# A change to a kernel

A Trainium2 kernel in Tile. Each change is traced through the code before it is run; then its result is given, and at the end why.

## The inputs

From the reference program:

~~~python
D_MODEL = 1024
BATCH = 1
SEQ = 256
DEPTH = 2
GRID_W = 64
CTX_LEN = 256
MIX_WIDTH = D_MODEL
F_WIDTH = D_MODEL // 4
F_GROUPS = 4
F_GROUP_DIM = F_WIDTH // F_GROUPS
ATT_WIDTH = D_MODEL // 2
ATT_HEADS = 4
V_DIM = ATT_WIDTH // ATT_HEADS
QK_DIM = V_DIM // 2
ATT_SCALE = QK_DIM ** -0.5
Q_BLOCK = 128
ROPE_HALF = QK_DIM // 2
ROPE_FREQS = ROPE_HALF // 2
ROPE_BASE = 10000.0
LRU_WIDTH = D_MODEL // 4
LRU_BLOCKS = 4
LRU_BLOCK_DIM = LRU_WIDTH // LRU_BLOCKS
LRU_C = 8.0
CONV_W = 4
CONV_LEFT = (CONV_W - 1) // 2
Q_OFF = F_WIDTH
K_OFF = Q_OFF + ATT_HEADS * 2 * QK_DIM
V_OFF = K_OFF + ATT_HEADS * 2 * QK_DIM
Y_OFF = V_OFF + ATT_WIDTH
R_OFF = Y_OFF + LRU_WIDTH
IN_WIDTH = R_OFF + LRU_WIDTH
N_GROUPS = 4
EXPERTS_PER_GROUP = 8
N_EXPERTS = N_GROUPS * EXPERTS_PER_GROUP
TOP_K = 2
D_EXPERT = D_MODEL // 2
MOE_BLOCK = 256
N_MOD = 6
EPS = 1e-6
kernel_name = 'hybrid_fourier_diffattn_rglru_hmoe_dit'
~~~

The reference program's inputs, by name, type and shape:

~~~text
x: float32 [1, 256, 1024]
c: float32 [1, 1024]
ctx: float32 [1, 256, 1024]
c_ctx: float32 [1024]
w_mod: float32 [2, 1024, 6144]
b_mod: float32 [2, 6144]
norm1_g: float32 [2, 1024]
norm2_g: float32 [2, 1024]
w_in: float32 [2, 1024, 2304]
q_norm_g: float32 [2, 64]
k_norm_g: float32 [2, 64]
lambda_q1: float32 [2, 64]
lambda_k1: float32 [2, 64]
lambda_q2: float32 [2, 64]
lambda_k2: float32 [2, 64]
subln_g: float32 [2, 128]
conv_w: float32 [2, 4, 256]
conv_b: float32 [2, 256]
gate_a_w: float32 [2, 2, 4, 64, 64]
gate_a_b: float32 [2, 2, 256]
gate_x_w: float32 [2, 2, 4, 64, 64]
gate_x_b: float32 [2, 2, 256]
lru_lambda: float32 [2, 2, 256]
w_out: float32 [2, 1024, 1024]
w_group: float32 [2, 1024, 4]
b_group: float32 [2, 4]
w_router: float32 [2, 1024, 32]
b_router: float32 [2, 32]
w1: float32 [2, 32, 1024, 512]
w3: float32 [2, 32, 1024, 512]
w2: float32 [2, 32, 512, 1024]
~~~

## The kernel

This version passes the check below. Parts that the changes do not touch are left out, as marked.

~~~python
# ... lines 1 to 5 stand in the diff
from concourse._compat import with_exitstack
FT = mybir.dt.float32
FR = mybir.dt.float32r
BF = mybir.dt.bfloat16
I32 = mybir.dt.int32
AF = mybir.ActivationFunctionType
OP = mybir.AluOpType
AX = mybir.AxisListType
ET = mybir.EngineType
D = 1024
LAYERS = 2
NE = 32
EPS = 1e-6
# ... lines 19 to 26 stand in the diff
def tile_backbone(
    ctx: ExitStack,
    tc: tile.TileContext,
    x: bass.AP,
    xc: bass.AP,
    w_mod: bass.AP,
    b_rows: bass.AP,
    norm2_g: bass.AP,
    w_in: bass.AP,
    qk_g: bass.AP,
    lamv: bass.AP,
    gates: bass.AP,
    w_out: bass.AP,
    w_gr: bass.AP,
# ... lines 41 to 43 left out
    w2: bass.AP,
    chan: bass.AP,
    const_a: bass.AP,
    const_b: bass.AP,
    out: bass.AP,
# ... lines 49 to 51 left out
):
    nc = tc.nc
    dbg = dbg or {}
    V, A, G, PE, SP = nc.vector, nc.scalar, nc.gpsimd, nc.tensor, nc.sync
    pp = ctx.enter_context(tc.tile_pool(name="persist", bufs=1))
    sp = ctx.enter_context(tc.tile_pool(name="slots", bufs=N_S))
# ... lines 58 to 64 stand in the diff
        return wp.tile([128, 512], dt, name="w", tag="w")
    def PS():
        return qp.tile([128, 512], FT, name="ps", tag="ps")
    def tiny(shape, tag, bufs=2, dt=FT):
        return tp.tile(shape, dt, name=tag, tag=tag, bufs=bufs)
    def f(ap):
        return ap.bitcast(FT)
    def v3(ap, b):
        return ap.rearrange("p (a b) -> p a b", b=b)
    def mm(o, l, r, start, stop):
        PE.matmul(o, l, r, start=start, stop=stop)
    def tap(name, ap):
        if name in dbg:
            G.dma_start(dbg[name], ap)
    xres = pp.tile([128, 4, D], FT, name="xres")
    ca = pp.tile([128, ENDA], FT, name="ca")
# ... lines 81 to 91 left out
    def rpow(o, a, n):
        G.tensor_tensor(out=o, in0=a, in1=negh[:, 0:n], op=OP.pow)
# ... lines 94 to 96 left out
    def issue(n):
        while state["issued"] < min(n, len(stream)):
            key, src, kk = stream[state["issued"]]
            t = S()
            dst = t[:, 0:2048].rearrange("p (k f) -> p k f", k=kk)
# ... lines 102 to 106 left out
        while key not in loaded:
# ... lines 108 to 111 left out
    def ahead(n):
        issue(min(state["used"] + n, state["lim"]))
    def kp(ap):
        return ap.rearrange("(k p) f -> p k f", p=128)
    def s_mod(l, n):
        for h in range(2):
            stream.append((("mod", l, n, h), kp(w_mod[l, h * 512:(h + 1) * 512, n * 512:(n + 1) * 512]), 4))
    def s_in(l, a, n, name, hs=(0, 1)):
        if n == 512:
            for h in hs:
                stream.append((("in", l, name, h), kp(w_in[l, h * 512:(h + 1) * 512, a:a + 512]), 4))
        else:
            stream.append((("in", l, name, 0), kp(w_in[l, :, a:a + n]), 8))
    def s_out(l):
        for c in range(2):
            cs = slice(c * 512, (c + 1) * 512)
            stream.append((("out", l, c, 0), [kp(w_out[l, 0:256, cs]), kp(w_out[l, 768:1024, cs])], 4))
            stream.append((("out", l, c, 1), kp(w_out[l, 256:768, cs]), 4))
    def s_exp(l, e):
        for h in range(2):
            stream.append((("w1", l, e, h), kp(w1[l, e, h * 512:(h + 1) * 512, :]), 4))
# ... lines 133 to 141 stand in the diff
    s_in(0, 0, 256, "f")
    s_mod(0, 3)
    s_mod(0, 1)
# ... lines 145 to 153 stand in the diff
        s_exp(0, e)
    first_1 = len(stream)
    s_in(1, 1792, 512, "ry")
# ... lines 157 to 162 stand in the diff
    ahead(9)
    lv = W()
    A.dma_start(lv[:, 0:512].rearrange("p (l v d) -> p l v d", l=2, v=4),
                lamv[None].to_broadcast([128, 2, 4, 64]))
    bm = pp.tile([128, 512], FT, name="bm")
    A.dma_start(bm, b_rows)
    ps = PS()
    PE.transpose(ps[:, 0:CV_END], ch[0:CV_END, :], ident[0:CV_END, 0:CV_END])
    V.tensor_copy(cv, ps[:, 0:CV_END])
    utri = pp.tile([128, 128], BF, name="utri")
    ones = pp.tile([128, 128], BF, name="ones")
    V.tensor_copy(utri, ca[:, UTRI:UTRI + 128])
    V.tensor_copy(ones, ca[:, ONES:ONES + 128])
# ... lines 176 to 178 left out
    cond = pp.tile([128, 8, 32], FT, name="cond")
# ... lines 180 to 185 left out
    def small_terms():
        V.tensor_scalar(hb, cvs(CV_GA, 16), 0.5, None, op0=OP.mult)
        la = tiny([128, 8], "la", 1)
        lb = tiny([128, 8], "lb", 1)
        lc = tiny([128, 8], "lc", 1)
        lam8 = cvs(CV_LAM, 8)
        V.tensor_scalar(la, lam8, -1.0, None, op0=OP.mult)
        V.tensor_tensor(out=lb, in0=la, in1=lam8, op=OP.min)
        A.activation(lb, lb, AF.Exp)
        V.tensor_scalar(lc, lb, 2.0, None, op0=OP.add)
        V.reciprocal(lc, lc)
        V.tensor_mul(lb, lb, lc)
        V.tensor_mul(lc, lb, lb)
        pol = tiny([128, 8], "pol", 1)
        V.tensor_scalar(pol, lc, 1.0 / 17, 1.0 / 15, op0=OP.mult, op1=OP.add)
        for m in (13, 11, 9, 7, 5, 3, 1):
            V.tensor_mul(pol, pol, lc)
            V.tensor_scalar(pol, pol, 1.0 / m, None, op0=OP.add)
        V.tensor_mul(pol, pol, lb)
        V.tensor_scalar(la, la, 0.0, 4.0, op0=OP.max, op1=OP.mult)
        V.scalar_tensor_tensor(sp4, pol, 8.0, la, op0=OP.mult, op1=OP.add)
        lvv = lv.rearrange("p (l m t d) -> p (l m) t d", l=2, m=2, t=2)
        lpr = W()
        lprv = lpr[:, 0:256].rearrange("p (a d) -> p a d", d=64)
        V.tensor_mul(lprv, lvv[:, :, 0, :], lvv[:, :, 1, :])
        ls = tiny([128, 4], "ls", 1)
        V.reduce_sum(ls, lprv, axis=AX.X)
        A.activation(ls, ls, AF.Exp)
        lam_init = [0.8 - 0.6 * math.exp(-0.3 * l) for l in range(LAYERS)]
        for l in range(LAYERS):
            V.tensor_sub(lam[:, l:l + 1], ls[:, 2 * l:2 * l + 1], ls[:, 2 * l + 1:2 * l + 2])
            V.tensor_scalar(lam[:, l:l + 1], lam[:, l:l + 1], lam_init[l], -1.0, op0=OP.add, op1=OP.mult)
            V.tensor_scalar(subg[:, l:l + 1], cvs(CV_SUB + l, 1), 1.0 - lam_init[l], None, op0=OP.mult)
# ... lines 219 to 225 stand in the diff
            mm(pb, self[:, col:col + 1].to_broadcast([128, 128]), e, j == 0, j == 1)
    def run(g, n=99):
        for _ in range(n):
            if next(g, run) is run:
# ... lines 230 to 242 stand in the diff
            e = W()
            A.copy(e, ps)
        else:
            e = W(FR), W(FR)
# ... lines 247 to 266 stand in the diff
        V.tensor_sub(e[1], acc, f(e[0]))
        yield
# ... lines 269 to 281 stand in the diff
                mm(pc[:, 2 * j:2 * j + 96], e[:, j * 128:(j + 1) * 128], ca[:, SELCOL:SELCOL + 96], True, True)
            yield
            which, h = n // 2, n % 2
            dst = ab1[l][:, which, h * 4:(h + 1) * 4, :]
            b = cvs(CV_BM + 16 * l + 8 * which + 4 * h, 4)
            V.tensor_tensor(out=dst, in0=pc[:, 0:8].rearrange("p (a c) -> p a c", c=2),
                            in1=b[:, :, None].to_broadcast([128, 4, 2]), op=OP.add)
            if which == 1:
                g1 = cvs(CV_N1 + 8 * l + 4 * h, 4)
# ... lines 291 to 344 stand in the diff
        return ss, rs
    def stats(tt, junk, ss, rs):
        A.activation(junk, xres[:, tt], AF.Square, accum_out=ss[:, tt:tt + 1])
        G.tensor_scalar(ss[:, tt:tt + 1], ss[:, tt:tt + 1], 1.0 / D, EPS, op0=OP.mult, op1=OP.add)
        rpow(rs[:, tt:tt + 1], ss[:, tt:tt + 1], 1)
    def norm1(l):
        xn = [S(), S()]
        ss, rs = rstd_of(4, "n1")
        for tt in range(4):
            o = xn[tt // 2][:, (tt % 2) * D:(tt % 2 + 1) * D]
            stats(tt, o, ss, rs)
            V.tensor_scalar(o, xres[:, tt], rs[:, tt:tt + 1], None, op0=OP.mult)
        return xn
    def xpose(xn, d):
        ps = PS()
        for tt in range(4):
            a = (tt % 2) * D + d * 128
            PE.transpose(ps[:, tt * 128:(tt + 1) * 128], xn[tt // 2][:, a:a + 128], ident)
        return ps
    def hmake(l, src, d, hh, hl):
        t = W()
        for c in range(2):
            cs = slice((1 - c) * 256, (2 - c) * 256)
            A.activation(t[:, cs], src[:, cs], AF.Identity, bias=ab1[l][:, 0, d, c:c + 1], scale=ab1[l][:, 1, d, c:c + 1])
        o = slice((d % 4) * 512, (d % 4 + 1) * 512)
        V.tensor_copy(hh[d // 4][:, o], t)
        V.tensor_sub(hl[d // 4][:, o], t, f(hh[d // 4][:, o]))
    def split(src, n=512):
# ... lines 373 to 376 left out
    def win(l, name, n, hh, hl, outs):
        per = 4 if n == 512 else 8
        t, ws = [None], {}
        def prep(k):
            if k in ws or k > 7:
                return
            if k % per == 0:
                t[0] = take(("in", l, name, k // per))
                ahead(LOOK_MIX)
            src = t[0][:, (k % per) * n:(k % per + 1) * n]
            if n == 512:
                ws[k] = split(src)
            else:
                w = W(FR)
                ws[k] = w[:, 0:n], w[:, n:2 * n]
                A.copy(ws[k][0], src)
                G.tensor_sub(ws[k][1], src, f(ws[k][0]))
        def step(k, part=None):
            prep(k)
            wh, wl = ws[k]
            a = hh[k // 4][:, (k % 4) * 512:(k % 4 + 1) * 512]
            b = hl[k // 4][:, (k % 4) * 512:(k % 4 + 1) * 512]
            for o, first, i, ts in outs[slice(*part) if part else slice(0, 4)]:
                cs = slice(i * 128, (i + 1) * 128)
                if first:
                    mm(o, wh[:, cs], a[:, ts], k == 0, False)
                    mm(o, wh[:, cs], b[:, ts], False, False)
                    mm(o, wl[:, cs], a[:, ts], False, k == 7)
                else:
                    mm(o, a[:, cs], wh[:, 0:n], k == 0, False)
                    mm(o, b[:, cs], wh[:, 0:n], False, False)
                    mm(o, a[:, cs], wl[:, 0:n], False, k == 7)
        step.prep = prep
        return step
    def mixer(l):
        last = l == LAYERS - 1
# ... lines 413 to 418 stand in the diff
        sg = cb[:, ENDB + 256:ENDB + 512].rearrange("p (i j d) -> p i j d", i=2, j=2)
        def rope_tables(i):
            for j in range(2):
                V.tensor_mul(cg[:, i, j], cb[:, COS + j * 64:COS + (j + 1) * 64], qkg[:, i])
                gsw = qkg[:, i].rearrange("p (h s e) -> p h s e", h=2, s=2)
                sn = cb[:, SIN + j * 64:SIN + (j + 1) * 64].rearrange("p (h s e) -> p h s e", h=2, s=2)
# ... lines 425 to 479 stand in the diff
            u = pr[h].rearrange("p (s t) -> p s t", s=2)
            o = xr[:, h * 512:(h + 1) * 512].rearrange("p (s t) -> p s t", s=2)
            cw = CV_CW + 8 * l + h
            V.tensor_scalar(o, u, cvs(cw + 2, 1), cvs(CV_CB + 2 * l + h, 1), op0=OP.mult, op1=OP.add)
# ... lines 484 to 498 stand in the diff
        def lru_load(h):
            gw = W()
            A.dma_start(gw.rearrange("p (g d o) -> p g d o", g=2, d=2), gates[l, h])
            lru[h] = S(), S(), gw
        def lru_gates(h, d):
            s1, s2, gw = lru[h]
# ... lines 505 to 507 left out
            pa, pi = PS(), PS()
            mm(pa, gw[:, d * 128:(d + 1) * 128], xh, True, True)
            mm(pi, gw[:, 256 + d * 128:256 + (d + 1) * 128], xh, True, True)
            yield
# ... lines 512 to 523 left out
        def lru_rest(h):
            s1, s2, _ = lru.pop(h)
# ... lines 526 to 528 left out
            yield
            fwd, bwd = s2[:, 0:512], s2[:, 512:1024]
            V.tensor_tensor_scan(fwd, s1[:, 0:512], s1[:, 1024:1536], 0.0, op0=OP.mult, op1=OP.add)
            for c0, first in ((512, 0.0), (768, bwd[:, 0:1])):
                c = slice(c0, c0 + 256)
                V.tensor_tensor_scan(s2[:, c][:, ::-1], s1[:, c][:, ::-1], s1[:, 1024 + c0:1280 + c0][:, ::-1], first,
                                     op0=OP.mult, op1=OP.add)
            yield
            t = s2[:, 1024:1536]
            V.tensor_add(t[:, tok], fwd[:, tok], bwd[:, tok])
            V.scalar_tensor_tensor(t[:, tok], yg[:, h * 512:(h + 1) * 512][:, tok], 0.5, t[:, tok], op0=OP.mult, op1=OP.mult)
            tap(f"rec{l}{h}", t)
# ... lines 541 to 573 stand in the diff
                PE.transpose(pt[:, h * 128:(h + 1) * 128], o[:, h * 128:(h + 1) * 128], ident)
            if i == 1:
                A.copy(v3(kt, 512)[:, :, tt * 128:(tt + 1) * 128], v3(pt, 128))
# ... lines 577 to 642 stand in the diff
            po = fb[j]
            o = po[:, s * 256:(s + 1) * 256]
# ... lines 645 to 651 stand in the diff
                yield
                t = W()
                V.tensor_copy(t[:, tok], po[:, tok])
                tap(f"four{l}{j}", t)
                yield
                yield from parts_of(j, t)
        class Step:
            def __init__(self, qt, h):
# ... lines 660 to 666 stand in the diff
                    ps = PS()
                    mm(ps[:, 0:nk], qz[m][:, q], kt[:, h * 512:h * 512 + nk], True, True)
                    self.ps.append(ps)
                    V.reduce_max(self.mx[:, m:m + 1], ps[:, 0:nk], axis=AX.X)
                V.tensor_scalar(self.mx, self.mx, -0.125, None, op0=OP.mult)
            def exps(self):
                self.p = [W(), W()]
                self.rr = tiny([128, 2], "rr", 4)
                for m in range(2):
                    A.activation(self.p[m][:, 0:self.nk], self.ps[m][:, 0:self.nk], AF.Exp, bias=self.mx[:, m:m + 1],
                                 scale=0.125, accum_out=self.rr[:, m:m + 1])
            def mix(self):
# ... lines 679 to 686 left out
            def turn(self):
                nk, p = self.nk, self.p
                pt = PS()
# ... lines 690 to 699 left out
        def att_rms(qt):
# ... lines 701 to 703 left out
            ss = tiny([128, 4], "as", 2)
            V.reduce_sum(ss, v3(sq, 128), axis=AX.X)
            V.tensor_mul(ss, ss, i)
            V.tensor_mul(ss, ss, i)
            V.tensor_scalar(ss, ss, 1.0 / 128, EPS, op0=OP.mult, op1=OP.add)
            fs = tiny([128, 4], "af", 2)
            rpow(fs, ss, 4)
            return sq, fs
        def att_norm(qt, sq, fs):
            V.tensor_mul(fs, fs, ir[qt])
            V.tensor_tensor(out=v3(sq, 128), in0=v3(po[qt], 128), in1=fs[:, :, None].to_broadcast([128, 4, 128]), op=OP.mult)
        def att_out(qt, sq):
            pt = PS()
            for h in range(4):
                PE.transpose(pt[:, h * 128:(h + 1) * 128], sq[:, h * 128:(h + 1) * 128], ident)
# ... lines 719 to 726 stand in the diff
        n = len(seq)
# ... lines 728 to 745 stand in the diff
        for h in range(2):
            for d in range(2):
                at((h if last else 1 + 4 * h + d), lru_gates, h, d)
            at((3 + h) if last else 5 + 4 * h, lru_rest, h)
        lru_load(0)
        if last:
# ... lines 752 to 762 stand in the diff
            if j:
                steps[j - 1].turn()
            if j < n:
                steps[j].exps()
            active += [fn() for fn in todo[j]]
            advance()
            if norms:
                att_norm(*norms[0])
                outs.append(norms.pop(0)[0:2])
            elif outs:
                att_out(*outs.pop(0))
            if j < n:
                steps[j].mix()
            if j:
                steps[j - 1].av()
                if j % 4 == 0:
                    norms.append((seq[j - 1][0],) + att_rms(seq[j - 1][0]))
            if j == 4 and not last:
                lru_load(1)
            advance()
        while active:
# ... lines 784 to 794 stand in the diff
        nt = len(tts)
        r = {"tts": tts, "nt": nt}
        wg = W()
        G.memset(wg[:, 288:352], 0.0)
        A.dma_start(wg[:, 0:288].rearrange("p (k f) -> p k f", f=36), kp(w_gr[l]))
        bg = tiny([128, 36], "bg", 1)
        A.dma_start(bg, b_gr[l:l + 1].to_broadcast([128, 36]))
        s1h, s1l = [S(FR), S(FR)], [S(FR), S(FR)]
        ss = tiny([128, 4, 2], "n2s", 2)
        rs = tiny([128, 4], "n2r", 2)
        def square(i, c):
            j = W()
            A.activation(j, xres[:, tts[i], c * 512:(c + 1) * 512], AF.Square, accum_out=ss[:, i, c:c + 1])
        def gsl(i, c):
# ... lines 809 to 815 stand in the diff
            mm(p, mixh[b][:, a], wl, False, kk == 7)
        def src(c, kk):
            return raw[c][kk // 4][:, kk % 4 * 512:(kk % 4 + 1) * 512]
        ws = dict(enumerate(pre))
        pw = [PS() for _ in range(nt)]
        for kk in range(8):
            if kk == 1:
                last_out()
            for j in range(2, min(kk + 3, 8)):
                if j >= kk and j not in ws:
                    ws[j] = split(src(0, j))
            o = slice(kk % 4 * 512, (kk % 4 + 1) * 512)
            A.copy(s1h[kk // 4][:, o], src(1, kk))
# ... lines 829 to 832 left out
        for i, tt in enumerate(tts):
# ... lines 834 to 837 left out
        hh = [S(FR) for _ in range(nt // 2)]
        hl = [S(FR) for _ in range(nt // 2)]
# ... lines 840 to 860 left out
        def stage_c(i):
# ... lines 862 to 864 left out
            for b in range(2):
                pt = PS()
# ... lines 867 to 905 left out
        V.tensor_tensor(out=lg, in0=pl[:, 0:nt * 96].rearrange("p (t f) -> p t f", f=96)[:, :, 0:36],
                        in1=bg[:, None, :].to_broadcast([128, nt, 36]), op=OP.add)
        gl = lg[:, :, 0:4]
        c1 = [scratch(nt) for i in range(8)]
# ... lines 910 to 915 left out
        V.reduce_max(c1[0], gl, axis=AX.X)
        V.tensor_tensor(out=g4, in0=gl, in1=b3(c1[0], 4), op=OP.is_equal)
        V.tensor_tensor(out=g4, in0=g4, in1=t4, op=OP.mult)
        V.reduce_max(c1[1], g4, axis=AX.X)
        V.tensor_tensor(out=g4, in0=g4, in1=b3(c1[1], 4), op=OP.is_equal)
        V.tensor_scalar(g4, g4, 1e30, -1e30, op0=OP.mult, op1=OP.add)
        em = scratch(nt, 32)
        V.tensor_tensor(out=em.rearrange("p t (g e) -> p t g e", g=4), in0=lg[:, :, 4:36].rearrange("p t (g e) -> p t g e", g=4),
                        in1=g4[:, :, :, None].to_broadcast([128, nt, 4, 8]), op=OP.add)
        oh = [scratch(nt, 32) for i in range(2)]
# ... lines 926 to 936 left out
        pr = PS()
# ... lines 938 to 981 left out
    def moe(l, r, n_exp=NE):
        tts, nt, hh, hl = r["tts"], r["nt"], r["hh"], r["hl"]
# ... lines 984 to 989 left out
            o = tp.tile([128, 4, 2, 3, 64], FR, name="oh", tag="oh", bufs=1)
# ... lines 991 to 997 left out
        def gather(g):
            o = ohs[g]
            xt = S()
            for dd in range(4):
                ps = PS()
# ... lines 1003 to 1029 left out
        def onehot_t(p):
            o = ohs[p // 2]
            res = []
            for q in range(2):
                pt = PS()
                for i in range(nt):
                    src = o[:, i, p % 2].rearrange("p b s -> p (b s)")[:, 64 * q:64 * q + 128]
# ... lines 1037 to 1069 left out
        def combine(ot, ys, end=False):
            for n in range(2 * nt):
                h, i = (n % 2, n // 2) if end else (n // nt, n % nt)
                tt = tts[i]
                ps = PS()
# ... lines 1075 to 1083 left out
        def overflow(e, wa, wb_, wd):
            v = nc.values_load(r["nbi"][0:1, e:e + 1], min_val=0, max_val=nt * 128 // CAP - 1)
            with tc.If(v > 0):
                rc = tiny([128, 4], "rc", 1)
                V.tensor_copy(rc[:, 0:nt], r["rm3"][:, :, e // 2, e % 2])
                with tc.For_i(0, v, 1):
                    o, ot, y0, y1 = [W(FR) for _ in range(4)]
                    s0, s1 = W(), W()
                    pa, pb = PS(), PS()
# ... lines 1093 to 1138 left out
        for p in range(n_exp // 2):
            px, py = None, None
            sh = tiny([128, 512], "sh", 1)
            for q in range(2):
# ... lines 1143 to 1148 left out
                xt = xts[g]
# ... lines 1150 to 1160 left out
                ht = hid_t(e, sh, PS())
                if q == 0:
                    px, py = PS(), PS()
                    down(ht, wt_["w2"], px[0:64, :], py[64:128, :])
                else:
                    down(ht, wt_["w2"], px[64:128, :], py[0:64, :])
                overflow(e, wt_["w1"], wt_["w3"], wt_["w2"])
                ahead(LOOK)
# ... lines 1169 to 1178 stand in the diff
            ahead(8)
            moe(l, r, n_exp)
        tap(f"x{l}", xres)
        state["lim"] = 1 << 30
def constants(np):
    a = np.zeros((128, ENDA), np.float32)
    i = np.arange(128)
    a[:, IDENT:IDENT + 128] = np.eye(128)
    a[i % 32 == 0, SELCOL] = 1
    a[i % 32 == 1, SELCOL + 1] = 1
    a[:, UTRI:UTRI + 128] = i[:, None] < i[None]
    a[:, ONES:ONES + 128] = 1
    a[:, IOTA:IOTA + 64] = np.arange(1, 65)
    a[:, T32:T32 + 32] = 32 - np.arange(32)
# ... lines 1193 to 1198 stand in the diff
    for g in range(2):
        s = slice(g * 64, g * 64 + 64)
        b[s, DFTD + g * 64:DFTD + g * 64 + 64] = np.cos(ang)
        b[s, DFTD + 128 + g * 64:DFTD + 128 + g * 64 + 64] = np.sin(ang)
    t = np.arange(256)
    ang = 2 * np.pi * ((t[:, None] * t[None]) % 256) / 256
# ... lines 1205 to 1208 left out
    for k in range(2):
        tok = k * 128 + i
        for h, pos in enumerate((tok // 64, tok % 64)):
# ... lines 1212 to 1218 left out
def arrays_of(inputs):
    import numpy as np
    g = {k: np.ascontiguousarray(v) for k, v in inputs.items()}
    ca, cb = constants(np)
# ... lines 1223 to 1243 left out
def kernel(**inputs):
# ... lines 1245 to 1249 left out
    for name, a in arrays_of(inputs).items():
        a = np.ascontiguousarray(a)
        arrays[f"in_{name}"] = a
        args.append(nc.dram_tensor(f"in_{name}", a.shape, mybir.dt.from_np(a.dtype), kind="ExternalInput").ap())
    for i, (shape, dtype) in enumerate(_OUTS):
        args.append(nc.dram_tensor(f"out_{i}", shape, mybir.dt.from_np(np.dtype(dtype)), kind="ExternalOutput").ap())
# ... lines 1256 to 1259 left out
~~~

## The check

Each version is built for the chip and then run in the instruction-level simulator with its race detector on. The run must end, and the outputs must be finite and agree with the reference within bounds. A version can fail by a data race, a semaphore race, a deadlock, NaN or inf, wrong values, a read of memory that it has not written, or a refusal by the build. The simulator fills memory that was never written with NaN and refuses most reads of bytes that still belong to an earlier tile. Tile gives a tile its slot at its first write; tiles of one tag take their slots in the order in which the code first writes them, while other ready work may be reordered; a deadlock over slots is found when the kernel is built.

## Change 1, to the kernel above

~~~diff
--- before.py
+++ after.py
@@ -1,5 +1,5 @@
 import math
-from contextlib import ExitStack, nullcontext
+from contextlib import ExitStack
 import concourse.bass as bass
 import concourse.tile as tile
 from concourse import mybir
@@ -19,8 +19,8 @@
 CAP = 64
 N_S = 18
 N_W = 12
-IDENT, SELCOL, UTRI, ONES, IOTA, T32, T4, THR, NEGH, ENDA = (
-    0, 128, 224, 352, 480, 544, 576, 580, 587, 619)
+IDENT, SELCOL, UTRI, ONES, IOTA, T32, T4, THR, NEGH, EPSC, ENDA = (
+    0, 128, 224, 352, 480, 544, 576, 580, 587, 619, 620)
 DFTD, CT, ST, COS, SIN, ENDB = 0, 256, 768, 1280, 1408, 1536
 CV_C, CV_N1, CV_CW, CV_CB, CV_GA, CV_GX, CV_LAM, CV_SUB, CV_BM, CV_END = 0, 16, 32, 48, 52, 60, 68, 76, 78, 110
 @with_exitstack
@@ -58,7 +58,6 @@
     wp = ctx.enter_context(tc.tile_pool(name="work", bufs=N_W))
     tp = ctx.enter_context(tc.tile_pool(name="tiny", bufs=1))
     qp = ctx.enter_context(tc.tile_pool(name="psum", bufs=8, space=bass.MemoryType.PSUM))
-    dp = ctx.enter_context(tc.tile_pool(name="dram", bufs=1, space=bass.MemoryType.DRAM))
     def S(dt=FT):
         return sp.tile([128, 2048], dt, name="s", tag="s")
     def W(dt=FT):
@@ -133,9 +132,10 @@
             stream.append((("w3", l, e, h), kp(w3[l, e, h * 512:(h + 1) * 512, :]), 4))
         for h in range(2):
             stream.append((("w2", l, e, h), kp(w2[l, e, h * 256:(h + 1) * 256, :]), 2))
-    plan = {"k": [(0, 1, 4), (0, 1, 5)], "q": [(0, 1, 6), (1, 1, 2)], "v": [(1, 1, 3), (0, 1, 7)],
-            "att": [(1, 1, 0), (1, 1, 8), (1, 1, 1), (1, 1, 9), (1, 0, 4), (1, 1, 10), (1, 0, 5), (1, 1, 11), (1, 0, 6),
-                    (1, 0, 7), (1, 0, 8), (1, 0, 9), (1, 0, 10), (1, 0, 11)]}
+    plan = {("k", 0): [(1, 1, 0)], ("q", 0): [(1, 1, 1)], ("v", 0): [(1, 1, 2), (1, 1, 3)],
+            ("att", 0): [(1, 0, n) for n in range(4, 12)],
+            ("k", 1): [(0, 1, 4)], ("q", 1): [(1, 1, 5)], ("v", 1): [(1, 1, 6), (0, 1, 7)],
+            ("att", 1): [(1, 1, n) for n in range(8, 12)]}
     s_mod(0, 2)
     s_mod(0, 0)
     s_in(0, 1792, 512, "ry", (0,))
@@ -145,9 +145,9 @@
     s_in(0, 1792, 512, "ry", (1,))
     for name, a in (("k", 768), ("q", 256), ("v", 1280)):
         s_in(0, a, 512, name)
-        for _, l, n in plan[name]:
+        for _, l, n in plan[name, 0]:
             s_mod(l, n)
-    for _, l, n in plan["att"]:
+    for _, l, n in plan["att", 0]:
         s_mod(l, n)
     s_out(0)
     for e in range(n_exp):
@@ -157,6 +157,10 @@
     s_in(1, 0, 256, "f")
     for name, a in (("k", 768), ("q", 256), ("v", 1280)):
         s_in(1, a, 512, name)
+        for _, l, n in plan[name, 1]:
+            s_mod(l, n)
+    for _, l, n in plan["att", 1]:
+        s_mod(l, n)
     s_out(1)
     for e in range(n_exp):
         s_exp(1, e)
@@ -219,7 +223,6 @@
         tap("sp4", sp4)
         tap("lam", lam)
     ab1 = [pp.tile([128, 2, 8, 2], FT, name=f"ab1_{l}") for l in range(LAYERS)]
-    mrow = dp.tile([4, D], FT, name="mrow")
     bc = {}
     def bcast(pb, col, parts):
         for j, e in enumerate(parts):
@@ -230,13 +233,14 @@
                 return
     def mod_pe(l, n):
         t = [take(("mod", l, n, 0)), take(("mod", l, n, 1))]
+        g = norm2_row(l, n)
         ps = PS()
         if n >= 4:
             r = l * 8 + n - 4
             mm(ps[0:32, :], ident[:, r:r + 1].to_broadcast([128, 32]), bm, True, False)
         for k in range(8):
-            g = 32 * (k % 4)
-            mm(ps[g:g + 32, :], cond[:, k, :], t[k // 4][:, (k % 4) * 512:(k % 4 + 1) * 512],
+            q = 32 * (k % 4)
+            mm(ps[q:q + 32, :], cond[:, k, :], t[k // 4][:, (k % 4) * 512:(k % 4 + 1) * 512],
                k < 4 and not (n >= 4 and k == 0), k >= 4)
         yield
         if n < 4:
@@ -247,20 +251,22 @@
             A.copy(e[0], ps)
             V.tensor_sub(e[1], ps, f(e[0]))
         yield
-        yield from mod_rows(l, n, e)
+        yield from mod_rows(l, n, e, g)
     def mod_chunk(l, n):
         g = mod_pe(l, n)
         run(g, 2)
         return lambda: run(g)
     def mod_vec(l, n):
         t = [take(("mod", l, n, 0)), take(("mod", l, n, 1))]
+        g = norm2_row(l, n)
         acc = W()
         r = l * 8 + n - 4
         V.tensor_scalar(acc, bm, ident[:, r:r + 1], None, op0=OP.mult)
         for k in range(8):
             w = t[k // 4][:, (k % 4) * 512:(k % 4 + 1) * 512]
             V.scalar_tensor_tensor(acc, w, cond[:, k, 0:1], acc, op0=OP.mult, op1=OP.add)
-        yield
+            if k % 3 == 2:
+                yield
         e = W(FR), W(FR)
         A.copy(e[0], acc)
         yield
@@ -269,13 +275,16 @@
         pb = PS()
         bcast(pb, 2, e)
         yield
-        A.copy(acc[0:1, :], pb[0:1, :])
-        mod_store(l, n, acc)
+        mod_evac(l, n, 0, pb, g)
     def mod_of(spec):
         return mod_pe(*spec[1:]) if spec[0] == 1 else mod_vec(*spec[1:])
-    def mod_store(l, n, t):
-        A.dma_start(mrow[(n - 4) // 2:(n - 4) // 2 + 1, (n % 2) * 512:(n % 2 + 1) * 512], t[0:1, :])
-    def mod_rows(l, n, e):
+    def norm2_row(l, n):
+        if n // 2 != 4:
+            return None
+        g = W()
+        A.dma_start(g, norm2_g[l:l + 1, n % 2 * 512:(n % 2 + 1) * 512].to_broadcast([128, 512]))
+        return g
+    def mod_rows(l, n, e, g):
         if n < 4:
             pc = PS()
             for j in range(4):
@@ -291,54 +300,25 @@
                 V.tensor_scalar(dst, dst, 1.0, None, op0=OP.add)
                 V.tensor_tensor(out=dst, in0=dst, in1=g1[:, :, None].to_broadcast([128, 4, 2]), op=OP.mult)
             return
-        which, h = (n - 4) // 2, n % 2
         for c in range(2 if l == 0 else 1):
             pb = PS()
             bcast(pb, c, e)
             yield
+            mod_evac(l, n, c, pb, g)
+            yield
+    def mod_evac(l, n, c, src, g):
+        which, h = (n - 4) // 2, n % 2
+        if which not in bc:
             if l == 0:
-                if which not in bc:
-                    bc[which] = S()
-                dst = bc[which][:, c * D + h * 512:c * D + (h + 1) * 512]
-                mod_evac(l, which, h, dst, pb)
+                bc[which] = S()
             else:
-                r = W()
-                A.copy(r[0:1, :], pb[0:1, :])
-                mod_store(l, n, r)
-            yield
-    n2 = {}
-    def load_n2(l):
-        n2[l] = [W(), W()]
-        for h in range(2):
-            A.dma_start(n2[l][h], norm2_g[l:l + 1, h * 512:(h + 1) * 512].to_broadcast([128, 512]))
-    def mod_evac(l, which, h, dst, src):
+                t = S()
+                bc[which], bc[which + 1] = t[:, 0:D], t[:, D:2 * D]
+        dst = bc[which][:, c * D + h * 512:c * D + (h + 1) * 512]
         if which == 2:
-            if l not in n2:
-                load_n2(l)
-            V.scalar_tensor_tensor(dst, src, 1.0, n2[l][h], op0=OP.add, op1=OP.mult)
+            V.scalar_tensor_tensor(dst, src, 1.0, g, op0=OP.add, op1=OP.mult)
         else:
             A.copy(dst, src)
-    def mod_reload(l):
-        load_n2(l)
-        for which in range(4):
-            if which % 2 == 0:
-                both = S()
-            t = both[:, (which % 2) * D:(which % 2 + 1) * D]
-            bc[which] = t
-            A.dma_start(t, mrow[which:which + 1, :].to_broadcast([128, D]))
-            if which == 2:
-                for h in range(2):
-                    V.scalar_tensor_tensor(t[:, h * 512:(h + 1) * 512], t[:, h * 512:(h + 1) * 512], 1.0, n2[l][h],
-                                           op0=OP.add, op1=OP.mult)
-    def pairs_of(fl):
-        st = []
-        def go(i):
-            if st:
-                run(st.pop())
-            if i < len(fl):
-                st.append(mod_of(fl[i]))
-                run(st[0], 2 if fl[i][0] == 1 else 1)
-        return go
     def rstd_of(tts, tag):
         ss = tiny([128, 4], tag + "s", 2)
         rs = tiny([128, 4], tag + "r", 2)
@@ -413,6 +393,14 @@
         tok = slice(256, 512) if last else slice(0, 512)
         qts = (2, 3) if last else (0, 1, 2, 3)
         nt = len(qts)
+        tw, t0 = nt * 128, qts[0]
+        def halves(dt=FT):
+            if not last:
+                return S(dt), S(dt)
+            t = S(dt)
+            return t[:, 0:D], t[:, D:2 * D]
+        def qsl(ap, tt):
+            return v3(ap, tw)[:, :, (tt - t0) * 128:(tt - t0 + 1) * 128]
         cb = S()
         qkg = tiny([128, 2, 64], "qkg", 1)
         cg = cb[:, ENDB:ENDB + 256].rearrange("p (i j d) -> p i j d", i=2, j=2)
@@ -425,55 +413,54 @@
                 so = sg[:, i, j].rearrange("p (h s e) -> p h s e", h=2, s=2)
                 for s in range(2):
                     V.tensor_mul(so[:, :, s], sn[:, :, s], gsw[:, :, 1 - s])
-        with tc.manual_schedule():
-            xn = norm1(l)
-            hh, hl = [S(FR), S(FR)], [S(FR), S(FR)]
-            if l == 0:
-                px = [xpose(xn, d) for d in range(4)]
-                xt = S()
-                for d in range(4, 8):
-                    ps = xpose(xn, d)
-                    (V.tensor_copy if d % 2 else A.copy)(xt[:, (d - 4) * 512:(d - 3) * 512], ps)
-                mod_chunk(0, 2)()
-                mod_chunk(0, 0)()
+        xn = norm1(l)
+        hh, hl = [S(FR), S(FR)], [S(FR), S(FR)]
+        if l == 0:
+            px = [xpose(xn, d) for d in range(4)]
+            xt = S()
+            for d in range(4, 8):
+                ps = xpose(xn, d)
+                (V.tensor_copy if d % 2 else A.copy)(xt[:, (d - 4) * 512:(d - 3) * 512], ps)
+            mod_chunk(0, 2)()
+            mod_chunk(0, 0)()
+        else:
+            px = {d: xpose(xn, d) for d in range(2)}
+        py = [PS(), PS()]
+        pr = [PS(), PS()]
+        pf = [None, None]
+        ry = win(l, "ry", 512, hh, hl,
+                 [(py[0][:, tok], True, 0, tok), (py[1][:, tok], True, 1, tok),
+                  (pr[0], True, 2, slice(0, 512)), (pr[1], True, 3, slice(0, 512))])
+        A.dma_start(qkg, qk_g[l:l + 1].to_broadcast([128, 2, 64]))
+        ry.prep(0)
+        fouts = []
+        fw = win(l, "f", 256, hh, hl, fouts)
+        for d in range(8):
+            hmake(l, px[d] if l or d < 4 else xt[:, (d - 4) * 512:(d - 3) * 512], d, hh, hl)
+            if l and d < 6:
+                px[d + 2] = xpose(xn, d + 2)
+            if d == 0:
+                pf = [PS(), PS()]
+                fouts += [(pf[j][:, tok], True, j, tok) for j in range(2)]
+            fw.prep(d)
+            if d == 0:
+                SP.dma_start(cb[:, 0:ENDB], const_b)
+            if l == 0 and d == 2:
+                small_terms()
+            if d in (5, 6):
+                rope_tables(6 - d)
+            ry.prep(d + 1)
+            if l == 0 and d == 3:
+                c3 = mod_chunk(0, 3)
+                fw(3)
+                c3()
+                c1 = mod_chunk(0, 1)
+                ry(3, (0, 2))
+                c1()
+                ry(3, (2, 4))
             else:
-                px = {d: xpose(xn, d) for d in range(2)}
-            py = [PS(), PS()]
-            pr = [PS(), PS()]
-            pf = [None, None]
-            ry = win(l, "ry", 512, hh, hl,
-                     [(py[0][:, tok], True, 0, tok), (py[1][:, tok], True, 1, tok),
-                      (pr[0], True, 2, slice(0, 512)), (pr[1], True, 3, slice(0, 512))])
-            A.dma_start(qkg, qk_g[l:l + 1].to_broadcast([128, 2, 64]))
-            ry.prep(0)
-            fouts = []
-            fw = win(l, "f", 256, hh, hl, fouts)
-            for d in range(8):
-                hmake(l, px[d] if l or d < 4 else xt[:, (d - 4) * 512:(d - 3) * 512], d, hh, hl)
-                if l and d < 6:
-                    px[d + 2] = xpose(xn, d + 2)
-                if d == 0:
-                    pf = [PS(), PS()]
-                    fouts += [(pf[j][:, tok], True, j, tok) for j in range(2)]
-                fw.prep(d)
-                if d == 0:
-                    SP.dma_start(cb[:, 0:ENDB], const_b)
-                if l == 0 and d == 2:
-                    small_terms()
-                if d in (5, 6):
-                    rope_tables(6 - d)
-                ry.prep(d + 1)
-                if l == 0 and d == 3:
-                    c3 = mod_chunk(0, 3)
-                    fw(3)
-                    c3()
-                    c1 = mod_chunk(0, 1)
-                    ry(3, (0, 2))
-                    c1()
-                    ry(3, (2, 4))
-                else:
-                    fw(d)
-                    ry(d)
+                fw(d)
+                ry(d)
         xr = S()
         yg = xr[:, 1024:2048]
         def conv(h):
@@ -484,15 +471,20 @@
             V.scalar_tensor_tensor(o[:, :, 1:], u[:, :, :-1], cvs(cw, 1), o[:, :, 1:], op0=OP.mult, op1=OP.add)
             V.scalar_tensor_tensor(o[:, :, :-1], u[:, :, 1:], cvs(cw + 4, 1), o[:, :, :-1], op0=OP.mult, op1=OP.add)
             V.scalar_tensor_tensor(o[:, :, :-2], u[:, :, 2:], cvs(cw + 6, 1), o[:, :, :-2], op0=OP.mult, op1=OP.add)
-        def gelu(h):
-            yo = yg[:, h * 512:(h + 1) * 512]
+        def conv_gelu(h):
             y2 = W()
             A.activation(y2[:, tok], py[h][:, tok], AF.Square)
+            conv(h)
+            yield
+            yo = yg[:, h * 512:(h + 1) * 512]
             V.tensor_scalar(y2[:, tok], y2[:, tok], 0.044715, 1.0, op0=OP.mult, op1=OP.add)
             V.tensor_mul(y2[:, tok], y2[:, tok], py[h][:, tok])
+            yield
             A.activation(y2[:, tok], y2[:, tok], AF.Tanh, scale=math.sqrt(2.0 / math.pi))
+            yield
             V.scalar_tensor_tensor(yo[:, tok], y2[:, tok], 1.0, py[h][:, tok], op0=OP.add, op1=OP.mult)
-        uf = [W(), W()]
+        ufz = S()
+        uf = ufz[:, 0:512], ufz[:, 512:D]
         for j in range(2):
             A.copy(uf[j][:, tok], pf[j][:, tok])
         lru = {}
@@ -541,33 +533,38 @@
             yield
             yield from parts_of(2 + h, t)
         def parts_of(i, t):
-            o = slice(i * 512, (i + 1) * 512)
-            A.copy(mixh[1][:, o][:, tok], t[:, tok])
-            yield
-            G.tensor_sub(mixl[1][:, o][:, tok], t[:, tok], f(mixh[1][:, o][:, tok]))
+            o = slice(i * tw, (i + 1) * tw)
+            A.copy(mixh[1][:, o], t[:, tok])
+            yield
+            G.tensor_sub(mixl[1][:, o], t[:, tok], f(mixh[1][:, o]))
         def qk_post(i, tt, ps):
             pv = ps.rearrange("p (a d) -> p a d", d=64)
             kn = W()
             A.activation(kn, ps, AF.Square)
-            ss = tiny([128, 8], "qs", 3)
-            V.reduce_sum(ss, v3(kn, 64), axis=AX.X)
-            V.tensor_scalar(ss, ss, 1.0 / 64, EPS, op0=OP.mult, op1=OP.add)
-            rs = tiny([128, 8], "qr", 3)
-            rpow(rs, ss, 8)
+            yield
+            rs = tiny([128, 8], "qr", 4)
+            V.reduce_sum(rs, v3(kn, 64), axis=AX.X)
+            yield
+            A.activation(rs, rs, AF.Sqrt, bias=ca[:, EPSC:EPSC + 1], scale=1.0 / 64)
+            yield
+            V.reciprocal(rs, rs)
             V.tensor_tensor(out=v3(kn, 64), in0=pv, in1=rs[:, :, None].to_broadcast([128, 8, 64]), op=OP.mult)
             if tt < 2:
                 V.tensor_tensor(out=v3(kn, 64), in0=v3(kn, 64), in1=qkg[:, i][:, None, :].to_broadcast([128, 8, 64]), op=OP.mult)
-                return kn
-            o, t2 = W(), W()
-            V.tensor_tensor(out=v3(o, 64), in0=v3(kn, 64), in1=cg[:, i, tt - 2][:, None, :].to_broadcast([128, 8, 64]), op=OP.mult)
-            kv = kn.rearrange("p (a h s e) -> p a h s e", a=8, h=2, s=2)
-            tv = t2.rearrange("p (a h s e) -> p a h s e", a=8, h=2, s=2)
-            sv = sg[:, i, tt - 2].rearrange("p (h s e) -> p h s e", h=2, s=2)
-            for s in range(2):
-                V.tensor_tensor(out=tv[:, :, :, s], in0=kv[:, :, :, 1 - s],
-                                in1=sv[:, None, :, s].to_broadcast([128, 8, 2, 16]), op=OP.mult)
-            V.tensor_add(o, o, t2)
-            return o
+                o = kn
+            else:
+                o, t2 = W(), W()
+                V.tensor_tensor(out=v3(o, 64), in0=v3(kn, 64), in1=cg[:, i, tt - 2][:, None, :].to_broadcast([128, 8, 64]), op=OP.mult)
+                kv = kn.rearrange("p (a h s e) -> p a h s e", a=8, h=2, s=2)
+                tv = t2.rearrange("p (a h s e) -> p a h s e", a=8, h=2, s=2)
+                sv = sg[:, i, tt - 2].rearrange("p (h s e) -> p h s e", h=2, s=2)
+                for s in range(2):
+                    V.tensor_tensor(out=tv[:, :, :, s], in0=kv[:, :, :, 1 - s],
+                                    in1=sv[:, None, :, s].to_broadcast([128, 8, 2, 16]), op=OP.mult)
+                V.tensor_add(o, o, t2)
+            yield
+            yield
+            qk_transpose(i, tt, o)
         def qk_transpose(i, tt, o):
             pt = PS()
             for h in range(4):
@@ -577,66 +574,56 @@
             else:
                 for m in range(2):
                     r = slice(64 * m, 64 * m + 64)
-                    (A.copy if m else V.tensor_copy)(v3(qz[m], 512)[r, :, tt * 128:(tt + 1) * 128], v3(pt, 128)[r])
+                    (A.copy if m else V.tensor_copy)(qsl(qz[m], tt)[r], v3(pt, 128)[r])
+        def four_a(tt):
+            pz = PS()
+            for j in range(2):
+                mm(pz[:, j * 256:(j + 1) * 256], uf[j][:, tt * 128:(tt + 1) * 128], cb[:, DFTD:DFTD + 256], True, True)
+            yield
+            A.copy(zz[:, (tt - t0) * 512:(tt - t0 + 1) * 512], pz)
+        active = []
+        def advance():
+            for g in list(active):
+                if next(g, run) is run:
+                    active.remove(g)
         kt, vt = S(), S()
         pk = [PS() for _ in range(4)]
         kw = win(l, "k", 512, hh, hl, [(pk[tt], False, tt, None) for tt in range(4)])
-        pl_ = plan if l == 0 else {"k": [], "q": [], "v": [], "att": []}
-        gk, gq, gv = [pairs_of(pl_[n]) for n in "kqv"]
-        for k in range(8):
-            kw.prep(k)
-            kw.prep(k + 1)
-            kw(k)
-            if k in (0, 2):
-                conv(k // 2)
-            if k in (1, 3):
-                gelu(k // 2)
-            if k in (2, 4, 6):
-                gk((k - 2) // 2)
-        qz = [S(), S()]
-        for m in range(2):
-            G.memset(qz[m][64 * (1 - m):64 * (2 - m), :], 0.0)
+        qz = halves()
+        def phase(w, name, start):
+            mods = dict(zip(AT[name], plan[name, l]))
+            w.prep(0)
+            w.prep(1)
+            for k in range(8):
+                w(k, (0, 2))
+                active.extend(start(k))
+                if k in mods:
+                    active.append(mod_of(mods[k]))
+                advance()
+                w(k, (2, 4))
+                w.prep(k + 2)
+                if name == "k" and k in (4, 5):
+                    m = k - 4
+                    G.memset(qz[m][64 * (1 - m):64 * (2 - m), :], 0.0)
+                advance()
+            while active:
+                advance()
+        phase(kw, "k", lambda k: [conv_gelu(k)] if k < 2 else [])
         pq = [PS() for _ in range(nt)]
         qw = win(l, "q", 512, hh, hl, [(pq[i], False, tt, None) for i, tt in enumerate(qts)])
-        ko = {}
-        for k in range(8):
-            qw.prep(k)
-            qw.prep(k + 1)
-            qw(k)
-            if k < 4:
-                ko[k] = qk_post(1, k, pk[k])
-            if k in (2, 4, 6):
-                gq((k - 2) // 2)
-            if 2 <= k < 6:
-                qk_transpose(1, k - 2, ko.pop(k - 2))
+        phase(qw, "q", lambda k: [qk_post(1, k, pk[k])] if k < 4 else [])
         pv_ = [PS() for _ in range(4)]
         vw = win(l, "v", 512, hh, hl, [(pv_[tt], False, tt, None) for tt in range(4)])
-        for k in range(8):
-            vw.prep(k)
-            vw.prep(k + 1)
-            vw(k)
-            if k < nt:
-                ko[k] = qk_post(0, qts[k], pq[k])
-            if k in (2, 4, 6):
-                gv((k - 2) // 2)
-            if 2 <= k < 2 + nt:
-                qk_transpose(0, qts[k - 2], ko.pop(k - 2))
+        zz = ufz[:, D:2 * D] if last else S()
+        phase(vw, "v", lambda k: ([qk_post(0, qts[k], pq[k])] if k < nt else []) +
+              ([four_a(qts[k - 2])] if 2 <= k < 2 + nt else []))
         for tt in range(4):
             (A.copy if tt % 2 else V.tensor_copy)(vt[:, tt * 512:(tt + 1) * 512], pv_[tt])
         tap(f"kt{l}", kt)
         tap(f"qz{l}", qz[0])
         tap(f"vt{l}", vt)
-        mixh, mixl = [S(FR), S(FR)], [S(FR), S(FR)]
-        zz = S()
-        att_block = ExitStack()
-        att_block.enter_context(tc.manual_schedule())
+        mixh, mixl = halves(FR), halves(FR)
         fb = {}
-        def four_a(tt):
-            pz = PS()
-            for j in range(2):
-                mm(pz[:, j * 256:(j + 1) * 256], uf[j][:, tt * 128:(tt + 1) * 128], cb[:, DFTD:DFTD + 256], True, True)
-            yield
-            A.copy(zz[:, tt * 512:(tt + 1) * 512], pz)
         def four_b(j, s):
             if j not in fb:
                 fb[j] = PS()
@@ -645,7 +632,7 @@
             i = 0
             for t in range(2):
                 for q, base in ((0, CT), (1, ST)):
-                    a = (2 * s + t) * 512 + j * 256 + q * 128
+                    a = (2 * s + t - t0) * 512 + j * 256 + q * 128
                     mm(o, zz[:, a:a + 128], cb[:, base + t * 256:base + (t + 1) * 256], i == 0, i == 3)
                     i += 1
             if s == 1:
@@ -660,7 +647,7 @@
                 self.qt, self.h, self.nk = qt, h, 256 if qt < 2 else 512
             def scores(self):
                 nk, h, qt = self.nk, self.h, self.qt
-                q = slice(h * 512 + qt * 128, h * 512 + (qt + 1) * 128)
+                q = slice(h * tw + (qt - t0) * 128, h * tw + (qt - t0 + 1) * 128)
                 self.ps = []
                 self.mx = tiny([128, 2], "mx", 4)
                 for m in range(2):
@@ -719,8 +706,7 @@
             t = W()
             A.activation(t, pt, AF.Identity, scale=subg[:, l:l + 1])
             tap(f"att{l}{qt}", t)
-            oh = v3(mixh[0], 512)[:, :, qt * 128:(qt + 1) * 128]
-            ol = v3(mixl[0], 512)[:, :, qt * 128:(qt + 1) * 128]
+            oh, ol = qsl(mixh[0], qt), qsl(mixl[0], qt)
             V.tensor_copy(oh, v3(t, 128))
             G.tensor_sub(ol, v3(t, 128), f(oh))
         seq = [(qt, h) for qt in qts for h in range(4)]
@@ -728,18 +714,15 @@
         todo = [[] for _ in range(n + 1)]
         def at(i, fn, *a):
             todo[i].append(lambda: fn(*a))
-        if l == 0:
-            def mods(i):
-                g = mod_of(plan["att"][i])
-                next(g)
-                ahead(LOOK_ATT)
-                yield
-                yield from g
-            for i in range(len(plan["att"])):
-                at(i, mods, i)
+        def mods(i):
+            g = mod_of(plan["att", l][i])
+            next(g)
             ahead(LOOK_ATT)
-        for i, tt in enumerate(qts):
-            at(i, four_a, tt)
+            yield
+            yield from g
+        for i in range(len(plan["att", l])):
+            at(AT["att"][l][i], mods, i)
+        ahead(LOOK_ATT)
         for j in range(2):
             for s in ((1,) if last else (0, 1)):
                 at((2 + j) if last else 4 + 2 * j + s, four_b, j, s)
@@ -752,11 +735,7 @@
             lru_load(1)
         po, ir = {}, {}
         steps = [Step(*x) for x in seq]
-        norms, outs, active = [], [], []
-        def advance():
-            for g in list(active):
-                if next(g, run) is run:
-                    active.remove(g)
+        norms, outs = [], []
         for j in range(n + 1):
             if j < n:
                 steps[j].scores()
@@ -784,11 +763,8 @@
             advance()
         att_norm(*norms[0])
         outs = norms[0][0:2]
-        if l:
-            mod_reload(l)
         raw = [[take(("out", l, c, b)) for b in range(2)] for c in range(2)]
         pre = [split(raw[0][0][:, k * 512:(k + 1) * 512]) for k in range(2)]
-        att_block.close()
         return mixh, mixl, raw, pre, lambda: att_out(*outs)
     def proj_prep(l, mixh, mixl, raw, pre, last_out):
         tts = (2, 3) if l == LAYERS - 1 else (0, 1, 2, 3)
@@ -809,7 +785,7 @@
             a = (D if tts[i] < 2 else 0) + c * 512
             return slice(a, a + 512)
         def prods(p, i, kk, wh, wl):
-            a = slice(kk % 4 * 512 + tts[i] * 128, kk % 4 * 512 + (tts[i] + 1) * 128)
+            a = slice((kk % 4 * nt + i) * 128, (kk % 4 * nt + i + 1) * 128)
             b = 1 - kk // 4
             mm(p, mixh[b][:, a], wh, kk == 0, False)
             mm(p, mixl[b][:, a], wh, False, False)
@@ -1169,10 +1145,12 @@
             prev = (ots.pop(p), [parts(px), parts(py)])
         combine(*prev, True)
     LOOK, LOOK_MIX, LOOK_ATT = 11, 5, 5
+    AT = {"k": (3, 5), "q": (2, 4), "v": (3, 5), "att": ([3, 4, 6, 7, 9, 10, 12, 13], [0, 1, 2, 3])}
     state["lim"] = first_1 + 5
     for l in range(LAYERS):
-        mix = mixer(l)
+        bc.clear()
         with tc.manual_schedule():
+            mix = mixer(l)
             r = proj_prep(l, *mix)
             if stop == "mix0":
                 break
@@ -1193,6 +1171,7 @@
     a[:, T4:T4 + 4] = 4 - np.arange(4)
     a[:, THR:THR + 7] = 64 * np.arange(1, 8)
     a[:, NEGH:NEGH + 32] = -0.5
+    a[:, EPSC] = EPS
     b = np.zeros((128, ENDB), np.float32)
     j = np.arange(64)
     ang = 2 * np.pi * ((j[:, None] * j[None]) % 64) / 64
~~~

### Trace

1. The hunks in order.
- Imports: `nullcontext` dropped.
- Constants: `EPSC` at column 619, `ENDA` 620.
- Pools: DRAM pool `dp` removed.
- `plan`: keyed by (name, layer). The layer-1 modulation chunks 4 to 11 move to layer 1's own stream.
- `mrow` removed.
- `mod_pe`, `mod_vec`: `g = norm2_row(l, n)`, one W tile; extra yields in `mod_vec`.
- `mod_store`, `mod_reload`, `load_n2`, `pairs_of` removed; `mod_evac` now creates `bc` entries.
- `mixer`: `tw`, `t0`, `halves`, `qsl` for a packed last layer; the inner `manual_schedule` blocks go.
- `gelu` merges into generator `conv_gelu`; `uf` becomes one S tile `ufz`.
- `parts_of`, `qk_post`, `qk_transpose`, `four_a`, `four_b`, `Step`, `att_out`, `prods`: indices by `tw`/`t0`; `qk_post` becomes a generator with a ScalarE Sqrt.
- `phase` drives the k, q, v products with `active` and `advance`.
- Attention schedule: `AT`, mods for both layers, `four_a` moved out.
- Driver: `bc.clear()`, and `mix = mixer(l)` goes inside `with tc.manual_schedule():`.
- `constants`: column `EPSC` filled.

2. `EPSC`. Is the new bias column written? `a = np.zeros((128, ENDA)...)` and `a[:, EPSC] = EPS` fill it on the host, and `ca` is `[128, ENDA]`. The load of `ca` is in omitted lines. The Sqrt computes sqrt(sum/64 + EPS), and `V.reciprocal` inverts it, which is the pair the Trainium skill's page "ScalarE: Activation LUTs" names in place of Rsqrt. Values are equivalent.

3. Packed indices, last layer: nt = 2, tw = 256, t0 = 2. `halves()` gives two 1024-column views; `v3(ap, 256)` has four heads. For tt = 3, `qsl` takes columns 128:256 of each head. `Step`: q = h*256 + (qt-2)*128, the same place. `parts_of(3, t)`: 768:1024. `prods`: kk%4 = 3, i = 1 gives (3*2+1)*128 = 896:1024. `four_a(3)` writes 512:1024 of `zz`, which is `ufz[:, D:2 * D]`; `four_b(j, 1)` reads (2+t-2)*512 + j*256 + q*128, at most 896:1024. With nt = 4 each formula reduces to the old one. These close.

4. Modulation rows. Layer 1 creates `bc[0], bc[1]` at n = 4 and `bc[2], bc[3]` at n = 8, from one S tile each. n = 5 and 7 write the second 512 columns. `bcast` writes all 128 partitions of `pb`, since its stationary operand is `to_broadcast([128, 128])`, so `mod_evac` reads written PSUM. `g` exists for n = 8 and 9, where `n // 2 == 4`, which is exactly `which == 2`. Removing `mrow` removes its writes and reads together.

5. PSUM in the k phase. `qp` has `bufs=8`, and every `PS()` is one bank. At k = 0, `py` (2), `pr` (2) and `pk` (4) fill 8; `pf` was read by `A.copy(uf[j]...)` just before. `conv_gelu(0)` ends at the second advance of k = 1, `conv_gelu(1)` at the second advance of k = 2. The layer-0 mod enters at k = 3, with four slots free. Closed.

6. PSUM in the q phase, layer 0. `pk` (4) and `pq` (4) fill 8. `qk_post` has five yields, so call 4 does the last read of `ps` (the first multiply) and call 6 runs `qk_transpose`. With two advances per trip, post 0 makes call 4 at the second advance of k = 1, freeing `pk[0]`. At k = 2, first advance, the mod takes that slot. At the second advance post 0 is first in the list and needs `pt`, while `pq` 4, `pk[1..3]` and the mod's `ps` hold 8. Does it stick? The only reader of that `pt` for i = 1 is `A.copy(v3(kt, 512)...)`. The freeing read of `pk[1]`, post 1's call 4, is on VectorE, and nothing of post 0's call 6 precedes it there. PE waits, VectorE proceeds, `pk[1]` is freed. This closes provided waits may be met by later-written work on another engine. The old first manual block already needed that: at d = 0, `px[1..3]` plus `pf`, `py`, `pr` make 9.

7. PSUM in the v phase, layer 0, by the same count. At k = 0, `pv_[0]`, `pv_[1]` and then `pv_[2]`, `pv_[3]` are first written and stay open to k = 7; `pq` holds 4. Total 8.
- k = 1, second advance: post 0's call 4 reads `pq[0]` last. Held: 7.
- k = 2: `start(2)` adds `qk_post(0, 2, pq[2])` and `four_a(0)`; `active` is [post 0, post 1, post 2, four_a 0].
- k = 2, first advance: post 0 passes between its two bare yields, post 1 does Sqrt, post 2 does Square, and `four_a` runs `pz = PS()` and its matmuls. Held: `pv_` 4, `pq[1..3]` 3, `pz` 1 = 8.
- k = 2, second advance: post 0 comes first and issues `PE.transpose(pt[:, ...` into a ninth tile.

8. Which release can supply that slot? `pv_` is read only after the phase. `pq[1]` is freed by post 1's call 4, `V.tensor_tensor(out=v3(kn, 64), in0=pv...`, on VectorE later in this same advance. `pz` is freed by `A.copy(zz[...], pz)`, on ScalarE, later still in this advance. `pq[2]` and `pq[3]` come in later trips. Unlike step 6, this is i = 0, whose evacuation is `(A.copy if m else V.tensor_copy)(qsl(qz[m], tt)[r], v3(pt, 128)[r])`: m = 0 on VectorE, m = 1 on ScalarE.

9. The order on each engine as written is then:
- PE: transposes of `pt` wait for a slot.
- VectorE: `V.tensor_copy` from `pt`, then the multiply that frees `pq[1]`.
- ScalarE: `A.copy` from `pt`, then the copy that frees `pz`.
Both freeing reads sit behind a read of `pt`, and `pt` cannot be written until one of them has run. Could an engine pass the blocked copy? The Trainium skill's PSUM page gives ScalarE and VectorE strict FIFO queues, so only a reordering by the builder could. Before the change this part lay outside the inner manual blocks, where ready work could be reordered. Now `mix = mixer(l)` is inside `with tc.manual_schedule():`, which should keep the written order. The body of that context is not printed; this is the one assumption.

10. Remaining places. Layer 1's v phase has `pq` 2, `pv_` 4, one `pz` and the mods, so more room; it is not reached. S and W totals depend on omitted lines and cannot be formed. New operands are legal: PSUM is read only by VectorE and ScalarE, and G's memset and subtractions work on SBUF.

11. Weighing: values, indices and first writes close. The earliest fault is the cycle at layer 0, v phase, k = 2, second advance: nine PSUM tiles for eight slots, with both possible releases queued behind readers of the ninth. It depends on no timing once written order holds, and a slot deadlock is found at build. The forecast is deadlock; the remaining doubt is how much freedom the manual schedule leaves.

Verdict before the run: it deadlocks (chance of passing: 17 in 100).

### Result

The version deadlocked.

~~~text
DeadlockException: Deadlock detected!
Tile ps_1075 (needed by I-1076, InstMatmult from kernel.py::571) is waiting for a slot of tag 'ps' (without tag= or offset=, a tile's tag is its name) of pool 'psum' (bufs=8); all of that tag's slots are held by ps_1060, ps_766, ps_767, ps_768, ps_992, ps_993, ps_994, ps_995.
If the tiles on a line above must be live at the same time, raise bufs= for their tag or give some of them another tag.
  line 1235, in kernel: with tile.TileContext(nc) as tc:
~~~

## Trying a fix

Steps 7 to 9 found it. ps_992 to ps_995 are pv_, ps_766 to ps_768 are pq[1] to pq[3], ps_1060 is pz, and ps_1075 is the pt of line 571. Starting four_a two trips later removes pz from the full trip.

~~~diff
--- before.py
+++ after.py
@@ -617,5 +617,5 @@
         zz = ufz[:, D:2 * D] if last else S()
         phase(vw, "v", lambda k: ([qk_post(0, qts[k], pq[k])] if k < nt else []) +
-              ([four_a(qts[k - 2])] if 2 <= k < 2 + nt else []))
+              ([four_a(qts[k - 4])] if 4 <= k < 4 + nt else []))
         for tt in range(4):
             (A.copy if tt % 2 else V.tensor_copy)(vt[:, tt * 512:(tt + 1) * 512], pv_[tt])
~~~

Layer 0 now peaks at eight: pv_, three pq and one pt at k = 2. At k = 3 the mod's tile replaces pq[1], again eight at most. At k = 4 pv_, pq[3], pc, pz and pt also make eight. The four starts still fit trips 4 to 7. zz is first written later, but no stream load is issued between. Attention-phase S and W totals rest on omitted lines and may hide another deadlock. Chance of passing: 70 in 100.

The patched version passed the check.

The run confirms that layer 0's v phase and everything behind it build, finish and match the reference in the simulator; the patched version was not run on a chip. The patch cures the fault for the check. It gives up the overlap of `four_a` with trips 2 and 3, in layer 1 as well, where two `pq` tiles leave room. The forecast's "no stream load is issued between" guessed at `take`, partly left out.

## Why change 1 failed

The deciding rule is that under `with tc.manual_schedule():` each engine keeps the written order, so a tile beyond `bufs=8` needs a freeing read that is not written behind a reader of that same tile on its engine. The full slots come from the `bufs=8` of `qp`.

Before the change the v loop stood outside manual scheduling, and `four_a` ran in the attention block, when no `pq` was left to read.

On a chip. The build stops while the instructions are being ordered, so no program exists and nothing reaches a chip.

The trace in hindsight. Steps 7 to 9 decided it.

Step 9 rested on a guess that `manual_schedule` keeps written order, since its body is not printed; the result supports it. Step 6's doubt is also settled for the build: the equally full q phase was passed, because there the freeing multiply sits on VectorE and the `kt` copy on ScalarE. The S and W totals of step 10 rested on left-out lines and still cannot be formed, but the patched version was built and run with them as they are, and passed. The trace named no second fault.

To carry over. When work moves under a manual schedule, count the live tiles of each tag at each advance. For a tile beyond `bufs`, check that the last use of some held tile neither depends on the waiting tile nor stands, on its engine, behind an instruction that does, directly or through another engine.
